# A change to a kernel

A Trainium2 kernel in Tile. Each change is traced through the code before it is run; then its result is given, and at the end why.

## The inputs

From the reference program:

~~~python
D_MODEL = 1024
BATCH = 1
SEQ = 512
DEPTH = 1
HEAD_DIM = 64
RWKV_HEADS = 8
RWKV_WIDTH = RWKV_HEADS * HEAD_DIM
ATT_Q_HEADS = 8
ATT_KV_HEADS = 2
ATT_GROUP = ATT_Q_HEADS // ATT_KV_HEADS
ATT_WIDTH = ATT_Q_HEADS * HEAD_DIM
KV_WIDTH = ATT_KV_HEADS * HEAD_DIM
WINDOW = 128
BLOCK = 128
DECAY_LORA = 32
ICLR_LORA = 32
GATE_LORA = 96
D_FF = 2816
N_BRANCH = 2
RMS_EPS = 1e-6
GN_EPS = 64e-5
RWKV_COLS = 3 * RWKV_WIDTH + DECAY_LORA + ICLR_LORA + GATE_LORA
ATT_COLS = ATT_WIDTH + 2 * KV_WIDTH
GATE_COLS = N_BRANCH * D_MODEL
IN_COLS = RWKV_COLS + ATT_COLS + GATE_COLS
kernel_name = "rwkv7_swa_sink_macaron_hybrid"
_first_inputs = setup_inputs
_narrow_inputs = setup_inputs
~~~

The reference program's inputs, by name, type and shape:

~~~text
x: float32 [1, 512, 1024]
ffn1_norm: float32 [1, 1024]
ffn1_w_gate: float32 [1, 1024, 2816]
ffn1_w_up: float32 [1, 1024, 2816]
ffn1_w_down: float32 [1, 2816, 1024]
mix_norm: float32 [1, 1024]
w_in: float32 [1, 1024, 4512]
rwkv_mu: float32 [1, 1696]
rwkv_w0: float32 [1, 512]
rwkv_w_lora_up: float32 [1, 32, 512]
rwkv_a0: float32 [1, 512]
rwkv_a_lora_up: float32 [1, 32, 512]
rwkv_g_lora_up: float32 [1, 96, 512]
rwkv_k_k: float32 [1, 512]
rwkv_k_a: float32 [1, 512]
rwkv_r_k: float32 [1, 8, 64]
rwkv_ln_w: float32 [1, 512]
rwkv_ln_b: float32 [1, 512]
attn_q_norm: float32 [1, 64]
attn_k_norm: float32 [1, 64]
attn_sinks: float32 [1, 8]
w_branch_rwkv: float32 [1, 512, 1024]
w_branch_attn: float32 [1, 512, 1024]
w_out: float32 [1, 1024, 1024]
ffn2_norm: float32 [1, 1024]
ffn2_w_gate: float32 [1, 1024, 2816]
ffn2_w_up: float32 [1, 1024, 2816]
ffn2_w_down: float32 [1, 2816, 1024]
final_norm: float32 [1, 1024]
~~~

## The kernel

This version passes the check below. Parts that the changes do not touch are left out, as marked.

~~~python
from contextlib import ExitStack, contextmanager
import concourse.bass as bass
import concourse.tile as tile
from concourse import mybir
from concourse._compat import with_exitstack
from concourse.masks import make_identity
F32 = mybir.dt.float32
F32R = mybir.dt.float32r
U8 = mybir.dt.uint8
AF = mybir.ActivationFunctionType
ALU = mybir.AluOpType
AX = mybir.AxisListType
P = 128
T = 512
RW = 512
D = 1024
KT = D // P
DFF = 2816
FT = DFF // P
GROUPS = ((0, 8), (8, 8), (16, 6))
PAIRS = (set(range(4, 22, 2)), set(range(0, 22, 2)))
SUMS = (1, 0, 1, 1)
HT = T // 2
EARLY = 8
SSQ = (0, 0, 1, 0, 1, 0, 1, 0)
FLUSH = {3: 0}
HD = 64
C = 64
NCH = T // C
NB = T // P
DECAY = 0.6065306597126334
RMS_EPS = 1e-6
GN_EPS = 64e-5
NEG = -1.0e30
PITCH = 4 * (16 * C + 16)
TINY = 1.0e-24
COL_R, COL_K, COL_V, COL_L = 0, 512, 1024, 1536
COL_Q, COL_AK, COL_AV, COL_GR, COL_GA = 1696, 2208, 2336, 2464, 3488
WU = 512
WB = {"a": (3, 3, 3), "b": (3, 3, 3)}
JOBS = ("k0 r0 v0 k1 r1 v1 K V q0 k2 r2 v2 q1 k3 r3 v3 q2 q3 "
        + " ".join([f"g{c}" for c in range(16)] + [f"b{c}" for c in range(8)])).split()
RATIO = 0.5
LUMP = 1280.0
XS = (1, 3, 5, 7)
LATE = 6
GEV = 0
AHEAD = 4
LOE = (1,)
WSUM = 1200.0
HOP = 900.0
class InOrder:
    def __init__(self, tc, engine):
        self.tc, self.engine = tc, engine
    def __getattr__(self, name):
        f = getattr(self.engine, name)
        return lambda *a, **k: self.tc.keep_in_program_order(f(*a, **k))
class Counted:
    def __init__(self, pe):
        self.pe, self.clock = pe, 0.0
    def matmul(self, out, lhsT, rhs, **k):
        self.pe.matmul(out, lhsT=lhsT, rhs=rhs, **k)
        self.clock += 4 * max(_free(lhsT) / 2, _free(rhs)) / 2.4
    def transpose(self, out, in_, ident):
        self.pe.transpose(out, in_, ident)
        self.clock += 2 * _free(in_) / 2.4
def interleave(lanes, pe, dense):
    ready = [0.0] * len(lanes)
    live = list(range(len(lanes)))
# ... lines 70 to 76 left out
        before = pe.clock
# ... lines 78 to 86 left out
def _free(a):
    n = 1
    for d in a.shape[1:]:
        n *= d
    return n
# ... lines 92 to 103 left out
):
    nc = tc.nc
    v, s, g, pe, dma = nc.vector, nc.scalar, nc.gpsimd, nc.tensor, nc.sync
    ALLP = slice(0, P)
    const = ctx.enter_context(tc.tile_pool(name="const", bufs=1))
    big = ctx.enter_context(tc.tile_pool(name="big", bufs=1))
    wpool = ctx.enter_context(tc.tile_pool(name="wpool", bufs=4))
    gp = ctx.enter_context(tc.tile_pool(name="gp", bufs=1))
    dram = ctx.enter_context(tc.tile_pool(name="dram", bufs=1, space=bass.MemoryType.DRAM))
    cur = {}
    ps = ctx.enter_context(tc.tile_pool(name="ps", bufs=4, space=bass.MemoryType.PSUM))
    def debug(name, ap):
        if dbg is not None and name in dbg:
            dma.dma_start(out=dbg[name], in_=ap)
    BUFS = {"g": 10, "w": 10, "t": 4, "hl": 4, "sm": 2, "fs": 2, "pt": 2, "AR": 3, "UV": 2, "GT": 2, "X": 2, "Zq": 2, "GI": 2,
            "bv": 2, "qn": 2, "S": 3, "tb": 2, "gt": 1, "xt": 3, "th": 4, "tl": 4, "rq": 2, "rd": 2, "Z": 2, "YT": 2, "W": 2, "h": 16, "wx": 6, "mg": 16, "o": 2}
    def slot(tag="g", shape=(P, T), dtype=F32, name=None):
        pool = gp if tag in ("g", "t", "hl", "sm", "fs", "gt") else cur["x" if tag in ("xt", "th", "tl", "wx") else "p"]
        return pool.tile(list(shape), dtype, tag=tag, name=name or tag, bufs=BUFS.get(tag, 1))
    @contextmanager
    def phase(name, which="p"):
        with tc.tile_pool(name=name, bufs=1) as p_:
            cur[which] = p_
            yield
    def psmm(st="a"):
        return ps.tile([P, T], F32, tag="mm" + st, name="mm", bufs=1)
    def pssm(st="a"):
        return ps.tile([P, T], F32, tag="sm" + st, name="sm", bufs=3)
    def load_raw(src, nk, nc_, st):
        raw = wpool.tile([P, WU], F32, tag="wr" + st, name="wr", bufs=WB[st][0])
        dma.dma_start(out=raw[:, :nk * nc_].rearrange("p (k c) -> p k c", c=nc_), in_=src)
        return raw
    def split_w(raw, nk, nc_, st, e=None):
        n = nk * nc_
        nb = WB[st]
        hi = wpool.tile([P, WU], F32R, tag="wh" + st, name="wh", bufs=nb[1])
        lo = wpool.tile([P, WU], F32R, tag="wl" + st, name="wl", bufs=nb[2])
        s.copy(out=hi[:, :n], in_=raw[:, :n])
        (e or v).tensor_tensor(out=lo[:, :n], in0=raw[:, :n], in1=hi[:, :n].bitcast(F32), op=ALU.subtract)
        return (hi[:, :n].rearrange("p (k c) -> p k c", c=nc_),
                lo[:, :n].rearrange("p (k c) -> p k c", c=nc_))
    def load_cols(w, c0, ncols, k0=0, k1=KT, st="a", raws=None, e=None):
        r = []
        view = None if raws else w.rearrange("(k p) c -> p k c", p=P)
        step = WU // ncols
        for k in range(k0, k1, step):
            n = min(step, k1 - k)
            raw = raws.pop(0) if raws else load_raw(view[:, k:k + n, c0:c0 + ncols], n, ncols, st)
            hi, lo = split_w(raw, n, ncols, st, e)
            r += [(hi[:, i, :], lo[:, i, :]) for i in range(n)]
        return r
    def mm3(acc, lhs, rhs, first=True, last=True):
        n = len(lhs)
        for k in range(n):
            (ah, al), (bh, bl) = lhs[k], rhs[k]
            pe.matmul(acc, lhsT=ah, rhs=bh, start=(first and k == 0), stop=False)
            pe.matmul(acc, lhsT=ah, rhs=bl, start=False, stop=False)
            pe.matmul(acc, lhsT=al, rhs=bh, start=False, stop=(last and k == n - 1))
    def split(src, hi, lo):
        s.copy(out=hi, in_=src)
        v.tensor_tensor(out=lo, in0=src, in1=hi.bitcast(F32), op=ALU.subtract)
    ident = const.tile([P, P], F32, name="ident")
    make_identity(nc, ident)
    ones = const.tile([P, P], F32, name="ones")
# ... lines 168 to 172 left out
    bones = const.tile([P, P], F32R, name="bones")
    g.tensor_copy(out=bones, in_=bones_)
    eps_rms = const.tile([P, 1], F32, name="eps_rms")
    g.memset(eps_rms, RMS_EPS)
    ffn1 = phase("ffn1"), phase("ffn1x", "x")
    for p_ in ffn1:
# ... lines 179 to 181 left out
    dma.dma_start(out=fn1[0:KT, :], in_=ffn1_norm[0].rearrange("(n p) -> n p", p=P))
    xtok = []
    first = {}
    def load_x(j):
        t_ = slot("xt", (P, NB, 2 * P))
        dma.dma_start(out=t_, in_=xv[:, :, j * 2 * P:(j + 1) * 2 * P])
        xtok.append(t_)
    def load_first(which, w, u, st):
        view = w.rearrange("(k p) c -> p k c", p=P)
        first.setdefault(which, []).append(load_raw(view[:, 4 * u:4 * u + 4, 0:P], 4, P, st))
# ... lines 192 to 201 left out
    fn1c = const.tile([P, KT], F32, name="fn1c")
    v.tensor_copy(out=fn1c, in_=vps[:, 0:KT])
    xT = [slot("g", name="xT") for k in range(KT)]
    x1d = dram.tile([D, T], F32, name="x1d")
    xh = [big.tile([P, T], F32R, name=f"xh{k}") for k in range(KT)]
    xl = [big.tile([P, T], F32R, name=f"xl{k}") for k in range(KT)]
    xhl = list(zip(xh, xl))
    rs = big.tile([P, T], F32, name="rs")
    def gain_split(k, src, gcol):
        a = s.activation(xh[k], src, AF.Copy, scale=gcol)
        return a, v.scalar_tensor_tensor(out=xl[k], in0=src, scalar=gcol, in1=xh[k].bitcast(F32),
                                         op0=ALU.mult, op1=ALU.subtract)
    ssq_acc = {}
    def ssq_add(k, src, e=None):
        sq = slot("t")
        s.activation(sq, src, AF.Square)
        if k == 0:
            ssq_acc["t"] = sq
        else:
            o = slot("t")
            e = e or (v if k in (1, 3, 5, 7) else g)
            e.tensor_tensor(out=o, in0=ssq_acc["t"], in1=sq, op=ALU.add)
            ssq_acc["t"] = o
    def newton(var, y0, o, tag="t", add=None):
        t_ = slot(tag)
        s.activation(t_, y0, AF.Square)
        if add is None:
            v.tensor_tensor(out=t_, in0=var, in1=t_, op=ALU.mult)
        else:
            v.scalar_tensor_tensor(out=t_, in0=var, scalar=add, in1=t_, op0=ALU.add, op1=ALU.mult)
        v.scalar_tensor_tensor(out=o, in0=t_, scalar=-3.0, in1=y0, op0=ALU.add, op1=ALU.mult)
    def rs_finish():
        p_ = pssm()
        pe.matmul(p_, lhsT=ones, rhs=ssq_acc["t"], start=True, stop=True)
        var = slot("t")
        s.activation(var, p_, AF.Identity, scale=1.0 / D, bias=eps_rms)
        y0 = slot("t")
        s.activation(y0, var, AF.Abs_reciprocal_sqrt)
        m_ = slot("t")
        newton(var, y0, m_)
        v.tensor_scalar(out=rs, in0=m_, scalar1=-0.5, scalar2=None, op0=ALU.mult)
    pe, v, s = (InOrder(tc, e) for e in (nc.tensor, nc.vector, nc.scalar))
    pgu = [pssm("a"), pssm("b")]
    wgu = [[], []]
    def first_split(j):
        wgu[j] += load_cols(None, 0, P, 0, 4, st="ab"[j], raws=first["gu"[j]])
    def first_mm(k):
        for j in (0, 1):
            mm3(pgu[j], wgu[j][k:k + 1], xhl[k:k + 1], first=(k == 0), last=(k + 1 == KT))
    def keep(k, p_):
        if k in XS:
            s.copy(out=xT[k], in_=p_)
        else:
            v.tensor_copy(out=xT[k], in_=p_)
    kept = []
    for k in range(KT):
        p_ = (psmm if k % 4 < 2 else pssm)("ab"[k % 2])
# ... lines 259 to 272 left out
    for k, p_ in kept:
# ... lines 274 to 282 left out
    rs_finish()
    def block_sums(x0, x1, g0, g1):
        a_ = slot("xt", (P, 4, HT))
        t_ = slot("xt", (P, 4, HT))
        lo_, hi_ = slice(0, HT), slice(HT, T)
        v.tensor_tensor(out=a_[:, 0, :], in0=x0[:, hi_], in1=x0[:, lo_], op=ALU.subtract)
        v.tensor_tensor(out=a_[:, 1, :], in0=x1[:, hi_], in1=x1[:, lo_], op=ALU.subtract)
        s.activation(a_[:, 2, :], x0[:, hi_], AF.Copy, scale=g0)
        s.activation(t_[:, 0, :], a_[:, 0, :], AF.Copy, scale=g0)
        for i, (b0, b1) in enumerate(((x1[:, hi_], t_[:, 0, :]), (x1[:, hi_], a_[:, 2, :]), (a_[:, 1, :], t_[:, 0, :]))):
            v.scalar_tensor_tensor(out=t_[:, 1 + i, :], in0=b0, scalar=g1, in1=b1, op0=ALU.mult, op1=ALU.subtract)
        h_ = slot("th", (P, 4, HT), F32R)
        l_ = slot("tl", (P, 4, HT), F32R)
        split(t_, h_, l_)
        return h_, l_
    tb, late, s1tag = [], [], ["g"]
    def flush(n=0):
        while len(late) > n:
            tb.append(block_sums(*late.pop(0)))
    def ffn_pair(ws, f):
        def b_(c):
            if c < 4:
                flush()
                return [(tb[j][0][:, c, :], tb[j][1][:, c, :]) for j in range(KT // 2)]
            k, t_ = {4: (0, 0), 5: (1, 0), 6: (1, 1)}[c]
            return [tuple(z[2 * j + k][:, t_ * HT:(t_ + 1) * HT] for z in (xh, xl)) for j in range(KT // 2)]
        raw = []
        for st, w in zip("ab", ws):
            w = w.rearrange("(j k p) c -> p j k c", p=P, k=2)
            q = {}
            for m in (0, 1):
                for k in (0, 1):
                    c = slice((f + m) * P, (f + m + 1) * P)
                    if m == 0:
                        q[m, k] = load_raw(w[:, :, k, c], KT // 2, P, st)
                    else:
                        q[m, k] = slot("wx", (P, WU))
                        dma.dma_start(out=q[m, k].rearrange("p (k c) -> p k c", c=P), in_=w[:, :, k, c])
            raw.append(q)
        def tt(e, o, a, b, op=ALU.add):
            e.tensor_tensor(out=o, in0=a, in1=b, op=op)
        def prod(which, c):
            o = pssm("ab"[cnt[0] % 2])
            cnt[0] += 1
            for j in (0, 1):
                mm3(o[:, j * HT:(j + 1) * HT], parts(which(j), j), b_(c))
            return o
        def parts(r, j):
            h_, l_ = split_w(r, KT // 2, P, "ab"[j])
            return [(h_[:, k, :], l_[:, k, :]) for k in range(KT // 2)]
        cnt = [0]
        E = [(v, g)[n] for n in SUMS]
        s1 = slot(s1tag[0], name="s1")
        p_ = prod(lambda j: raw[j][0, 0], 4)
        s.copy(out=s1, in_=p_)
        p_ = prod(lambda j: raw[j][0, 1], 5)
        x0 = slot("xt", (P, 2, T))
        tt(v, x0[:, 0], s1, p_)
        S = [slot("wx", (P, WU)) for _ in (0, 1)]
        for j in (0, 1):
            tt(E[0], S[j], raw[j][1, 0], raw[j][1, 1])
        p5 = prod(lambda j: S[j], 0)
        for j in (0, 1):
            tt(E[1], S[j], S[j], raw[j][0, 0], ALU.subtract)
        p_ = prod(lambda j: S[j], 1)
        tt(v, s1, s1, p_)
        for j in (0, 1):
            tt(E[2], raw[j][1, 0], raw[j][0, 0], raw[j][1, 0], ALU.subtract)
        p_ = prod(lambda j: raw[j][1, 0], 2)
        x1 = slot("xt", (P, 2, T))
        tt(v, x1[:, 0], s1, p_)
        tt(v, s1, s1, p5)
        tt(v, x1[:, 1], x1[:, 0], p5)
        p_ = prod(lambda j: raw[j][1, 1], 3)
        tt(v, x1[:, 0], x1[:, 0], p_, ALU.subtract)
        for j in (0, 1):
            tt(E[3], S[j], raw[j][0, 1], S[j], ALU.subtract)
        p_ = prod(lambda j: S[j], 6)
        tt(v, x0[:, 1], s1, p_)
        return x0, x1
    def ffn_h(wg, wu, f0, nf, pairs, ahead=None):
        hh = []
        def act(gate, up):
            sg = slot("t")
            sv = sg if len(gate.shape) == 2 else sg.rearrange("p (a c) -> p a c", a=2)
            v.tensor_tensor(out=sv, in0=gate, in1=rs if len(gate.shape) == 2 else rs.rearrange("p (a c) -> p a c", a=2),
                            op=ALU.mult)
            s.activation(sg, sg, AF.Silu)
            v.tensor_tensor(out=sv, in0=sv, in1=up, op=ALU.mult)
            h_ = slot("h", dtype=F32R)
            l_ = slot("h", dtype=F32R)
            split(sg, h_, l_)
            hh.append((h_, l_))
        for f in range(f0, f0 + nf):
            if f in FLUSH:
                flush(FLUSH[f])
            if f in pairs:
                for x_ in ffn_pair((wg, wu), f):
                    x_ = x_.rearrange("p t (m c) -> p t m c", m=2)
                    act(x_[:, :, 0, :], x_[:, :, 1, :])
                continue
            if f - 1 in pairs:
                continue
            pw = ahead.pop(0) if ahead else None
            if not pw:
                pw = [load_cols(wg, f * P, P), load_cols(wu, f * P, P, st="b")]
            if isinstance(pw[0], list):
                w, pw = pw, [pssm(), pssm("b")]
                for j in (0, 1):
                    mm3(pw[j], w[j], xhl)
            act(*pw)
        return hh
    rsh = slot("g", name="rsh")
    v.tensor_scalar(out=rsh, in0=rs, scalar1=0.5, scalar2=None, op0=ALU.mult)
    late += [(xT[j], xT[j + 1], fn1c[:, j:j + 1], fn1c[:, j + 1:j + 2]) for j in range(0, KT, 2)]
    for hi_, (f0, nf) in enumerate(GROUPS):
        hh = ffn_h(ffn1_w_gate[0], ffn1_w_up[0], f0, nf, PAIRS[0], [pgu, nextw] if hi_ == 0 else None)
        if hi_ == 0:
            later.close()
            cen = const.tile([P, HD], F32, name="cen")
            for h in (0, 1):
                v.tensor_scalar(out=cen[h * HD:(h + 1) * HD, :], in0=ident[h * HD:(h + 1) * HD, h * HD:(h + 1) * HD],
                                scalar1=-1.0 / HD, scalar2=None, op0=ALU.add)
            gmask = const.tile([P, 6, C], F32, name="gmask")
            g.memset(gmask, 1.0)
            for h in (0, 1):
                sl = gmask[h * HD:(h + 1) * HD]
                for a_, op_ in ((0, ALU.is_gt), (1, ALU.is_gt), (2, ALU.is_ge), (3, ALU.is_ge)):
                    g.affine_select(out=sl[:, a_, :], in_=sl[:, a_, :], compare_op=op_, fill=0.0,
                                    base=0, channel_multiplier=-1, pattern=[[1, C]])
            mcur = const.tile([P, P], F32, name="mcur")
            g.memset(mcur, 1.0)
            g.affine_select(out=mcur, in_=mcur, compare_op=ALU.is_ge, fill=0.0, base=0, channel_multiplier=-1,
                            pattern=[[1, P]])
            pprev = const.tile([P, P], U8, name="pprev")
            pf = slot("t")[:, 0:P]
            g.memset(pf, 1.0)
            g.affine_select(out=pf, in_=pf, compare_op=ALU.is_gt, fill=0.0, base=0, channel_multiplier=-1,
                            pattern=[[1, P]])
            v.tensor_copy(out=pprev, in_=pf)
            negs = const.tile([P, 1], F32, name="negs")
            g.memset(negs, NEG)
            smask = const.tile([P, NCH, C], F32, name="smask")
            g.memset(smask, 1.0)
            g.memset(smask[:, :, 0:1], 0.0)
            ctiny = const.tile([P, 1], F32, name="ctiny")
            g.memset(ctiny, -TINY)
            ctiny2 = const.tile([P, 1], F32, name="ctiny2")
            g.memset(ctiny2, TINY)
            eps_gn = const.tile([P, 1], F32, name="eps_gn")
# ... lines 433 to 437 left out
            def add_rows(name, ap, n):
                nonlocal pos
                g.dma_start(out=vin[pos:pos + n, 0:ap.shape[-1]], in_=ap)
                rows[name] = pos
                pos += n
# ... lines 443 to 458 left out
            NV = pos
            vps = pssm()
            pe.transpose(vps[:, 0:P], vin, ident)
            vec = const.tile([P, NV], F32, name="vec")
            v.tensor_copy(out=vec, in_=vps[:, 0:NV])
            def col(name, i=0):
                return vec[:, rows[name] + i:rows[name] + i + 1]
            mu0 = rows["mu"]
            omu = const.tile([P, 15], F32, name="omu")
            v.tensor_scalar(out=omu, in0=vec[:, mu0:mu0 + 15], scalar1=-1.0, scalar2=1.0, op0=ALU.mult, op1=ALU.add)
            hkk = const.tile([P, 4], F32, name="hkk")
            v.tensor_scalar(out=hkk, in0=vec[:, rows["k_k"]:rows["k_k"] + 4], scalar1=0.5, scalar2=None, op0=ALU.mult)
            omka = const.tile([P, 4], F32, name="omka")
            v.tensor_scalar(out=omka, in0=vec[:, rows["k_a"]:rows["k_a"] + 4], scalar1=-1.0, scalar2=1.0,
                            op0=ALU.mult, op1=ALU.add)
            hlnw = const.tile([P, 4], F32, name="hlnw")
            v.tensor_scalar(out=hlnw, in0=vec[:, rows["ln_w"]:rows["ln_w"] + 4], scalar1=-0.5, scalar2=None, op0=ALU.mult)
            qkg = const.tile([P, 2], F32, name="qkg")
            v.tensor_tensor(out=qkg[:, 0:1], in0=col("qn"), in1=col("kn"), op=ALU.mult)
            v.tensor_scalar(out=qkg[:, 1:2], in0=qkg[:, 0:1], scalar1=-0.5 * HD ** -0.5, scalar2=None, op0=ALU.mult)
            sink = const.tile([P, 8], F32, name="sink")
            g.dma_start(out=sink, in_=attn_sinks.partition_broadcast(P) if len(attn_sinks.shape) == 1
                        else attn_sinks[0].partition_broadcast(P))
        for k in range(KT):
            pd = psmm("ab"[k % 2])
            mm3(pd, load_cols(ffn1_w_down[0], k * P, P, f0, f0 + nf, st="ab"[k % 2]), hh)
            t_ = slot("t")
            v.tensor_tensor(out=t_, in0=pd, in1=rsh, op=ALU.mult)
            v.tensor_tensor(out=xT[k], in0=xT[k], in1=t_, op=ALU.add)
            if hi_ == len(GROUPS) - 1:
                gain_split(k, xT[k], col("mix_norm", k))
                ssq_add(k, xT[k])
                dma.dma_start(out=x1d[k * P:(k + 1) * P, :], in_=xT[k])
                debug(f"x1_{k}", xT[k])
    for p_ in ffn1[::-1]:
        p_.__exit__(None, None, None)
    rs_finish()
    win = w_in[0]
    def evac_shift(p_, mi, o, n=P):
        pt = slot("pt", (P, T + 4))
        g.memset(pt[:, 0:1], 0.0)
        v.tensor_tensor(out=pt[:n, 1:T + 1], in0=p_[:n], in1=rs[:n], op=ALU.mult)
        s.activation(o[:n], pt[:n, 1:T + 1], AF.Copy, scale=omu[:n, mi:mi + 1])
        v.scalar_tensor_tensor(out=o[:n], in0=pt[:n, 0:T], scalar=vec[:n, mu0 + mi:mu0 + mi + 1],
                               in1=o[:n], op0=ALU.mult, op1=ALU.add)
        return o
    mix1 = phase("mix1")
    mix1.__enter__()
    rsc = slot("rsc", (P, 2, NB))
    prs = pssm("b")
    for b in range(NB):
        pe.transpose(prs[:, b * P:(b + 1) * P], rs[:, b * P:(b + 1) * P], ident)
    prv = prs.rearrange("p (b c) -> p b c", c=P)[:, :, 0]
    v.tensor_copy(out=rsc[:, 0, :], in_=prv)
    s.activation(rsc[:, 1, :], prv, AF.Square, scale=HD ** -0.5)
    lor = [slot("GT", (P, 5, T), name="lor") for _ in (0, 1)]
    wlo, glo, l0, l1 = (lor[0][:, a, :] for a in range(4))
# ... lines 516 to 521 left out
    lod = dram.tile([3, RW, T], F32, name="lod")
    raw = load_raw(win.rearrange("(k p) c -> p k c", p=P)[:, :, COL_L:COL_L + HD], KT, HD, "a")
    lw = []
    for u in (0, 1):
        hi, lo = (wpool.tile([P, WU], F32R, tag=t_, name=t_, bufs=WB["a"][1]) for t_ in ("wha", "wla"))
# ... lines 527 to 547 left out
    gd = dram.tile([2 * D, T], F32, name="gd")
    COLS = {"k": COL_K, "r": COL_R, "v": COL_V, "q": COL_Q, "K": COL_AK, "V": COL_AV, "g": COL_GR, "b": 0}
    SHIFT = {"k": 4, "r": 0, "v": 8}
# ... lines 551 to 581 left out
    def next_job():
        for n, what in enumerate(jobs):
            c, i = what[0], int(what[1:] or 0)
            if c == "b" and not yas or c in SHIFT and i > begun["p"] + 1 or c == "q" and i > begun["a"] + 1:
                continue
            return jobs.pop(n)
        return None
    def dense_stream():
        ahead = []
        count = 0
# ... lines 592 to 620 left out
    def load_yas():
        for i in range(4):
            o = slot("t")
            dma.dma_start(out=o, in_=yd_[(4 + i) * P:(5 + i) * P, :])
            h_, l_ = (slot("w", dtype=F32R, name="yas") for _ in (0, 1))
            split(o, h_, l_)
            yas.append((h_, l_))
# ... lines 628 to 630 left out
    def need(*whats):
        while not all(w_ in done for w_ in whats):
            yield 300.0
# ... lines 634 to 653 left out
    gis = [dram.tile([2 * NCH * PITCH], F32, name="gi", bufs=2) for _ in (0, 1)]
    for a in gis:
        a = a[:].rearrange("(p c) -> p c", p=P)
        dma.dma_start(out=a[:, 0:T], in_=zero)
        dma.dma_start(out=a[:, T:], in_=zero[:, 0:a.shape[1] - T])
    def head_sums(x_, sx="a"):
        hi = slot("t", dtype=F32R, name="hi")
        s.copy(out=hi, in_=x_)
        lo = slot("t", dtype=F32R, name="lo")
        v.tensor_tensor(out=lo, in0=x_, in1=hi.bitcast(F32), op=ALU.subtract)
        yield WSUM
        o = pssm(sx)
        pe.matmul(o, lhsT=bones, rhs=hi, start=True, stop=False)
        pe.matmul(o, lhsT=bones, rhs=lo, start=False, stop=True)
        sp.clock += 430.0
        return o
    def lod_load(kind, i):
        o = slot("g")
        dma.dma_start(out=o, in_=lod[kind, i * P:(i + 1) * P, :])
        return o
    yd_ = dram.tile([D, T], F32, name="yd_")
    def prep(i):
# ... lines 676 to 678 left out
        sg = lod_load(0, i)
        av = lod_load(1, i)
        AR = slot("AR", (P, NCH, 2, C))
# ... lines 682 to 693 left out
        s.activation(E1, sg, AF.Exp, scale=-DECAY)
        s.activation(E2, dc, AF.Exp, scale=-DECAY)
        s.activation(E3, dc, AF.Exp, scale=DECAY)
# ... lines 697 to 700 left out
        s.activation(sq, km, AF.Square, scale=col("k_k", i))
# ... lines 702 to 708 left out
        newton(var, y0, m_, add=TINY)
# ... lines 710 to 714 left out
        BK = slot("BK", (P, NCH, 2, C))
        HS = (slice(0, HD), slice(HD, P))
# ... lines 717 to 720 left out
        s.activation(av, av, AF.Identity, scale=col("k_a", i), bias=omka[:, i:i + 1])
# ... lines 722 to 729 left out
        GT = slot("GT", (P, NCH // 2, 2, 6, C))
# ... lines 731 to 744 left out
        UV = slot("UV", (P, NCH, 2, C))
        s.copy(out=UV[HD:P, :, 0, :], in_=c3(pvv)[HD:P])
        v.tensor_copy(out=UV[0:HD, :, 1, :], in_=c3(pvv)[0:HD])
        st[i] = dict(AR=AR, GT=GT, UV=UV, q=q)
# ... lines 749 to 751 left out
        bv = slot("bv")
# ... lines 753 to 755 left out
    def blocks(t, b, i, j):
        base = t[:, i * b:(i + 1) * b, j * b:(j + 1) * b]
        ap = [list(q_) for q_ in base.ap]
        return bass.AP(tensor=base.tensor, offset=base.offset, ap=[ap[0], [2 * b * 17, 8 // b], ap[1], ap[2]])
    def bmm(o, a_, b_, pr, n, b, r=None):
        r = r or b
        np_ = o.shape[0]
        pv_ = pr[0:np_, 0:n * r * b * b].rearrange("p (m s c u) -> p m s c u", m=n, s=r, c=b)
        sh = [np_, r, b, b]
        for m in range(n):
            v.tensor_tensor(out=pv_[:, m], in0=a_[:, m].unsqueeze(2).broadcast_to(sh),
                            in1=b_[:, m].rearrange("p u c -> p c u").unsqueeze(1).broadcast_to(sh), op=ALU.mult)
        v.tensor_reduce(out=o, in_=pv_, axis=AX.X, op=ALU.add)
    def solve(i, st):
        GT = st["GT"]
        GI = slot("GI", (P, NCH, C))
        U = slot("U", (HD, 16, 16))
        Y = slot("Y", (HD, 16, 16))
# ... lines 774 to 777 left out
        tm = dram.tile([2 * NCH * PITCH], F32, name="tm", bufs=2)
        yd = dram.tile([HD, 256], F32, name="yd", bufs=2)
        gi = gis[i % 2]
        def mats(a, h):
            return a[h * NCH * PITCH:(h + 1) * NCH * PITCH].rearrange("(n z) -> n z", z=PITCH)[:, 0:C * C].rearrange(
                "n (s c) -> s n c", c=C)
        def diag(a, b, n, off):
            a = a[:].rearrange("(m z) -> m z", z=PITCH * b // C)[0:n]
            ap = [list(q_) for q_ in a.ap]
            return bass.AP(tensor=a.tensor, offset=a.offset + off, ap=[ap[0], [C, 16], [1, 16]])
# ... lines 788 to 790 left out
        dma.dma_start(out=U, in_=diag(tm, 16, HD, 0))
# ... lines 792 to 796 left out
        for b in (2, 4, 8):
            pr = slot("pr", (P, 512))
            V = slot("V", (HD, 64))[:, 0:8 * b].rearrange("p (m s c) -> p m s c", s=b, c=b)
# ... lines 800 to 802 left out
        dma.dma_start(out=yd, in_=Yf)
# ... lines 804 to 808 left out
        dma.dma_start(out=diag(gi, 16, HD, 0), in_=Y)
        yield 4500.0
        pr = slot("pr", (P, 512))
        W, X = slot("W", (P, 1, 4, 16)), slot("W", (P, 1, 4, 16))
        for o, a_, b_ in ((W, Y0, U1), (X, W, Y1)):
# ... lines 814 to 823 left out
    def wkv(i, sx):
# ... lines 825 to 827 left out
        HS = (slice(0, HD), slice(HD, P))
        OS = (slice(HD, P), slice(0, HD))
# ... lines 830 to 857 left out
        for n in range(NCH):
# ... lines 859 to 865 left out
            X = slot("X", (P, C))
# ... lines 867 to 902 left out
        dma.dma_start(out=gl, in_=lod[2, i * P:(i + 1) * P, :])
# ... lines 904 to 908 left out
        s.activation(var, pv_, AF.Identity, scale=1.0 / HD, bias=eps_gn)
# ... lines 910 to 917 left out
        v.tensor_tensor(out=ysb, in0=ysb, in1=st[i]["bv"], op=ALU.add)
# ... lines 919 to 924 left out
    def qk_norm(x_, gcol, o):
        sq = slot("w", name="tb")
        s.activation(sq, x_, AF.Square)
        yield 1000.0
        pss = yield from head_sums(sq, "b")
        yield 500.0
        var = slot("w", name="tb")
        s.activation(var, pss, AF.Identity, scale=1.0 / HD, bias=eps_rms)
        y0 = slot("w", name="tb")
        s.activation(y0, var, AF.Abs_reciprocal_sqrt)
        newton(var, y0, y0, "w")
        v.scalar_tensor_tensor(out=o, in0=x_, scalar=gcol, in1=y0, op0=ALU.mult, op1=ALU.mult)
# ... lines 937 to 960 left out
        rq = slot("rq", (P, 4, NB, 2))
# ... lines 962 to 972 left out
    def att(i):
        yield from att_q(i)
        (qn, rq), (kd, vtv) = qs_[i], kvs[0]
        kv = i // 2
        po = pssm("b")
        for h in (0, 1):
            hq = 2 * i + h
            hs = slice(h * HD, (h + 1) * HD)
            S = slot("w", name="S")
# ... lines 982 to 1031 left out
        dma.dma_start(out=yd_[(4 + i) * P:(5 + i) * P, :], in_=o)
        debug(f"ya{i}", o)
        yield 0.0
    st = [None] * 4
    kvs, qs_ = [], []
    def lane_p(j):
        for i in (j, j + 2):
            while i > 1 and st[i - 1] is None:
                yield 300.0
            yield from prep(i)
            yield from solve(i, st[i])
    def lane_w(j):
        for i in (j, j + 2):
            yield from wkv(i, "ab"[j])
    def lane_a():
        yield from att_kv()
        for i in range(4):
            yield from att(i)
        yield 3000.0
        load_yas()
        yield 3000.0
    interleave([lane_w(0), lane_w(1), lane_p(0), lane_p(1), lane_a()], sp, dense)
    for _ in dense:
# ... lines 1055 to 1062 left out
    ffn2x = phase("ffn2x", "x")
# ... lines 1064 to 1067 left out
        mg = []
# ... lines 1069 to 1081 left out
        acc = [[slot("g", name="acc") for _ in (0, 1)] for b in range(NB)]
# ... lines 1083 to 1104 left out
    prc = pssm()
    for b in range(NB):
        pe.transpose(prc[:, b * P:(b + 1) * P], rs[:, b * P:(b + 1) * P], ident)
    rcol = const.tile([P, NB], F32, name="rcol")
    v.tensor_scalar(out=rcol, in0=prc.rearrange("p (b c) -> p b c", c=P)[:, :, 0], scalar1=0.5, scalar2=None,
                    op0=ALU.mult)
    ffn2 = phase("ffn2")
    ffn2.__enter__()
    fs = const.tile([P, NB, 8], F32, name="fs")
    ov = out[0].rearrange("(b p) d -> p b d", p=P)
    for hi_, (f0, nf) in enumerate(GROUPS):
        hh = ffn_h(ffn2_w_gate[0], ffn2_w_up[0], f0, nf, PAIRS[1])
        if hi_ == len(GROUPS) - 1:
            fnb = [slot("wx", name="fnb") for _ in (0, 1)]
            for j in (0, 1):
                s.dma_start(out=fnb[j], in_=final_norm[0, j * 512:(j + 1) * 512].partition_broadcast(P))
        for dh in (0, 1):
            wd = []
            for f in range(nf):
                wd += load_cols(ffn2_w_down[0], dh * 512, 512, f0 + f, f0 + f + 1, st="ab"[f % 2])
            pds = ([psmm(), psmm("b"), pssm(), pssm("b")] if dh == 0
                   else [pssm(), pssm("b"), pssm(), pssm("b")])
            end = hi_ == len(GROUPS) - 1 and dh == 1
            nt = 6 if end else 0
            def down(f, b):
                bs = slice(b * P, (b + 1) * P)
                mm3(pds[b], [(a[:, bs], c[:, bs]) for a, c in hh[f:f + 1]], wd[f:f + 1],
                    first=(f == 0), last=(f + 1 == nf))
            for f in range(nf - nt):
                for b in range(NB):
                    down(f, b)
            for b in range(NB):
                for f in range(nf - nt, nf):
                    down(f, b)
                a_ = acc[b][dh]
                v.scalar_tensor_tensor(out=a_, in0=pds[b], scalar=rcol[:, b:b + 1], in1=a_, op0=ALU.mult, op1=ALU.add)
                if hi_ == len(GROUPS) - 1 and dh == 0:
                    j_ = slot("t")
                    s.activation(j_, a_, AF.Square, scale=1.0 / 32, accum_out=fs[:, b, 0:1])
                    v.tensor_scalar(out=fs[:, b, 1:2], in0=fs[:, b, 0:1], scalar1=RMS_EPS, scalar2=None, op0=ALU.add)
                    v.tensor_tensor(out=a_, in0=a_, in1=fnb[0], op=ALU.mult)
                if end:
                    m0, m1, y0, va, t0, t1, r_ = (fs[:, b, j:j + 1] for j in range(1, 8))
                    j_ = slot("t")
                    s.activation(j_, a_, AF.Square, scale=1.0 / 32, accum_out=m1)
                    s.activation(y0, m1, AF.Abs_reciprocal_sqrt, bias=m0)
                    v.tensor_tensor(out=va, in0=m1, in1=m0, op=ALU.add)
                    v.tensor_scalar(out=t0, in0=y0, scalar1=y0, scalar2=va, op0=ALU.mult, op1=ALU.mult)
                    v.tensor_scalar(out=t1, in0=t0, scalar1=-0.5, scalar2=1.5, op0=ALU.mult, op1=ALU.add)
                    v.tensor_tensor(out=r_, in0=t1, in1=y0, op=ALU.mult)
                    s.activation(acc[b][0], acc[b][0], AF.Copy, scale=r_)
# ... lines 1156 to 1160 left out
_INS = ["x", "ffn1_norm", "ffn1_w_gate", "ffn1_w_up", "ffn1_w_down", "mix_norm", "w_in", "rwkv_mu", "rwkv_w0",
# ... lines 1162 to 1164 left out
_OUTS = [((1, 512, 1024), "float32")]
def kernel(**inputs):
# ... lines 1167 to 1173 left out
    for name in _INS:
        a = _np.ascontiguousarray(inputs[name])
        arrays[f"in_{name}_dram"] = a
        args.append(nc.dram_tensor(f"in_{name}_dram", a.shape, _mybir.dt.from_np(a.dtype), kind="ExternalInput").ap())
    for i, (shape, dtype) in enumerate(_OUTS):
        dt = _mybir.dt.from_np(_np.dtype(dtype))
        args.append(nc.dram_tensor(f"out_{i}_dram", shape, dt, kind="ExternalOutput").ap())
# ... lines 1181 to 1186 left out
~~~

## The check

Each version is built for the chip and then run in the instruction-level simulator with its race detector on. The run must end, and the outputs must be finite and agree with the reference within bounds. A version can fail by a data race, a semaphore race, a deadlock, NaN or inf, wrong values, a read of memory that it has not written, or a refusal by the build. The simulator fills memory that was never written with NaN and refuses most reads of bytes that still belong to an earlier tile. Tile gives a tile its slot at its first write; tiles of one tag take their slots in the order in which the code first writes them, while other ready work may be reordered; a deadlock over slots is found when the kernel is built.

## Change 1, to the kernel above

~~~diff
--- before.py
+++ after.py
@@ -17,7 +17,10 @@
 KT = D // P
 DFF = 2816
 FT = DFF // P
-GROUPS = ((0, 8), (8, 8), (16, 6))
+GROUPS = ((0, 6), (6, 6), (12, 6), (18, 4))
+DOWN = (((0,), (0,), (0,), (0,)), ((0,), (0,), (0,), (0,)))
+HSUMS = (1, 1, 1, 1)
+DMUL = 1
 PAIRS = (set(range(4, 22, 2)), set(range(0, 22, 2)))
 SUMS = (1, 0, 1, 1)
 HT = T // 2
@@ -116,9 +119,9 @@
         if dbg is not None and name in dbg:
             dma.dma_start(out=dbg[name], in_=ap)
     BUFS = {"g": 10, "w": 10, "t": 4, "hl": 4, "sm": 2, "fs": 2, "pt": 2, "AR": 3, "UV": 2, "GT": 2, "X": 2, "Zq": 2, "GI": 2,
-            "bv": 2, "qn": 2, "S": 3, "tb": 2, "gt": 1, "xt": 3, "th": 4, "tl": 4, "rq": 2, "rd": 2, "Z": 2, "YT": 2, "W": 2, "h": 16, "wx": 6, "mg": 16, "o": 2}
+            "bv": 2, "qn": 2, "S": 3, "tb": 2, "gt": 1, "xt": 3, "th": 4, "tl": 4, "rq": 2, "rd": 2, "Z": 2, "YT": 2, "W": 2, "h": 12, "hh": 3, "hm": 3, "wx": 6, "mg": 16, "o": 2}
     def slot(tag="g", shape=(P, T), dtype=F32, name=None):
-        pool = gp if tag in ("g", "t", "hl", "sm", "fs", "gt") else cur["x" if tag in ("xt", "th", "tl", "wx") else "p"]
+        pool = gp if tag in ("g", "t", "hl", "sm", "fs") else cur["x" if tag in ("xt", "th", "tl", "wx") else "p"]
         return pool.tile(list(shape), dtype, tag=tag, name=name or tag, bufs=BUFS.get(tag, 1))
     @contextmanager
     def phase(name, which="p"):
@@ -299,69 +302,81 @@
     def flush(n=0):
         while len(late) > n:
             tb.append(block_sums(*late.pop(0)))
-    def ffn_pair(ws, f):
-        def b_(c):
-            if c < 4:
-                flush()
-                return [(tb[j][0][:, c, :], tb[j][1][:, c, :]) for j in range(KT // 2)]
-            k, t_ = {4: (0, 0), 5: (1, 0), 6: (1, 1)}[c]
-            return [tuple(z[2 * j + k][:, t_ * HT:(t_ + 1) * HT] for z in (xh, xl)) for j in range(KT // 2)]
-        raw = []
-        for st, w in zip("ab", ws):
-            w = w.rearrange("(j k p) c -> p j k c", p=P, k=2)
-            q = {}
-            for m in (0, 1):
-                for k in (0, 1):
-                    c = slice((f + m) * P, (f + m + 1) * P)
-                    if m == 0:
-                        q[m, k] = load_raw(w[:, :, k, c], KT // 2, P, st)
-                    else:
-                        q[m, k] = slot("wx", (P, WU))
-                        dma.dma_start(out=q[m, k].rearrange("p (k c) -> p k c", c=P), in_=w[:, :, k, c])
-            raw.append(q)
+    def wx_load(src, st, m):
+        if m == 0:
+            return load_raw(src, src.shape[1], src.shape[2], st)
+        o = slot("wx", (P, WU))
+        dma.dma_start(out=o[:, :src.shape[1] * src.shape[2]].rearrange("p (k c) -> p k c", c=src.shape[2]), in_=src)
+        return o
+    def winograd(load, shapes, prod):
+        J = (0, 1)
+        n = [a * b for a, b in shapes]
+        raw = [{(m, k): load(j, m, k) for m in J for k in J} for j in J]
+        count = [0]
         def tt(e, o, a, b, op=ALU.add):
             e.tensor_tensor(out=o, in0=a, in1=b, op=op)
-        def prod(which, c):
-            o = pssm("ab"[cnt[0] % 2])
-            cnt[0] += 1
-            for j in (0, 1):
-                mm3(o[:, j * HT:(j + 1) * HT], parts(which(j), j), b_(c))
+        def sums(e, outs, a, b, op=ALU.add):
+            for j in J:
+                tt((v, g)[e], outs[j][:, :n[j]], a(j)[:, :n[j]], b(j)[:, :n[j]], op)
+        def pr(which, c):
+            o = pssm("ab"[count[0] % 2])
+            count[0] += 1
+            prod(o, [split_w(which(j), *shapes[j], "ab"[j]) for j in J], c)
             return o
-        def parts(r, j):
-            h_, l_ = split_w(r, KT // 2, P, "ab"[j])
-            return [(h_[:, k, :], l_[:, k, :]) for k in range(KT // 2)]
-        cnt = [0]
-        E = [(v, g)[n] for n in SUMS]
         s1 = slot(s1tag[0], name="s1")
-        p_ = prod(lambda j: raw[j][0, 0], 4)
+        p_ = pr(lambda j: raw[j][0, 0], 4)
         s.copy(out=s1, in_=p_)
-        p_ = prod(lambda j: raw[j][0, 1], 5)
+        p_ = pr(lambda j: raw[j][0, 1], 5)
         x0 = slot("xt", (P, 2, T))
         tt(v, x0[:, 0], s1, p_)
-        S = [slot("wx", (P, WU)) for _ in (0, 1)]
-        for j in (0, 1):
-            tt(E[0], S[j], raw[j][1, 0], raw[j][1, 1])
-        p5 = prod(lambda j: S[j], 0)
-        for j in (0, 1):
-            tt(E[1], S[j], S[j], raw[j][0, 0], ALU.subtract)
-        p_ = prod(lambda j: S[j], 1)
+        S = [slot("wx", (P, WU)) for _ in J]
+        sums(SUMS[0], S, lambda j: raw[j][1, 0], lambda j: raw[j][1, 1])
+        p5 = pr(lambda j: S[j], 0)
+        sums(SUMS[1], S, lambda j: S[j], lambda j: raw[j][0, 0], ALU.subtract)
+        p_ = pr(lambda j: S[j], 1)
         tt(v, s1, s1, p_)
-        for j in (0, 1):
-            tt(E[2], raw[j][1, 0], raw[j][0, 0], raw[j][1, 0], ALU.subtract)
-        p_ = prod(lambda j: raw[j][1, 0], 2)
+        S3 = [raw[j][1, 0] for j in J]
+        sums(SUMS[2], S3, lambda j: raw[j][0, 0], lambda j: S3[j], ALU.subtract)
+        p_ = pr(lambda j: S3[j], 2)
         x1 = slot("xt", (P, 2, T))
         tt(v, x1[:, 0], s1, p_)
         tt(v, s1, s1, p5)
         tt(v, x1[:, 1], x1[:, 0], p5)
-        p_ = prod(lambda j: raw[j][1, 1], 3)
+        p_ = pr(lambda j: raw[j][1, 1], 3)
         tt(v, x1[:, 0], x1[:, 0], p_, ALU.subtract)
-        for j in (0, 1):
-            tt(E[3], S[j], raw[j][0, 1], S[j], ALU.subtract)
-        p_ = prod(lambda j: S[j], 6)
+        sums(SUMS[3], S, lambda j: raw[j][0, 1], lambda j: S[j], ALU.subtract)
+        p_ = pr(lambda j: S[j], 6)
         tt(v, x0[:, 1], s1, p_)
         return x0, x1
-    def ffn_h(wg, wu, f0, nf, pairs, ahead=None):
-        hh = []
+    def block(z, sums_, c):
+        if c < 4:
+            return [tuple(t_[:, c, :] for t_ in a) for a in sums_]
+        k, t_ = {4: (0, 0), 5: (1, 0), 6: (1, 1)}[c]
+        return [tuple(a[:, t_ * HT:(t_ + 1) * HT] for a in z[j + k]) for j in range(0, len(z), 2)]
+    def tiles(w):
+        return [[a[:, k, :] for a in w] for k in range(w[0].shape[1])]
+    def ffn_pair(ws, f):
+        def load(j, m, k):
+            c = slice((f + m) * P, (f + m + 1) * P)
+            return wx_load(ws[j].rearrange("(j k p) c -> p j k c", p=P, k=2)[:, :, k, c], "ab"[j], m)
+        def prod(o, w, c):
+            if c < 4:
+                flush()
+            for j in (0, 1):
+                mm3(o[:, j * HT:(j + 1) * HT], tiles(w[j]), block(xhl, tb, c))
+        return winograd(load, [(KT // 2, P)] * 2, prod)
+    def hidden_sums(x0, x1):
+        t_ = slot("xt", (P, 4, HT))
+        lo_, hi_ = slice(0, HT), slice(HT, T)
+        for i, (a, b) in enumerate(((x0[:, hi_], x0[:, lo_]), (x1[:, hi_], t_[:, 0, :]), (x1[:, hi_], x0[:, hi_]),
+                                    (t_[:, 1, :], x1[:, lo_]))):
+            (v, g)[HSUMS[i]].tensor_tensor(out=t_[:, i, :], in0=a, in1=b, op=ALU.subtract)
+        h_ = slot("hh", (P, 4, HT), F32R)
+        l_ = slot("hm", (P, 4, HT), F32R)
+        split(t_, h_, l_)
+        return h_, l_
+    def ffn_h(wg, wu, f0, nf, pairs, ahead=None, sums_=False):
+        hh, hs, raw_ = [], [], []
         def act(gate, up):
             sg = slot("t")
             sv = sg if len(gate.shape) == 2 else sg.rearrange("p (a c) -> p a c", a=2)
@@ -373,6 +388,10 @@
             l_ = slot("h", dtype=F32R)
             split(sg, h_, l_)
             hh.append((h_, l_))
+            raw_.append(sg)
+            if sums_ and len(raw_) == 2:
+                hs.append(hidden_sums(*raw_))
+                raw_.clear()
         for f in range(f0, f0 + nf):
             if f in FLUSH:
                 flush(FLUSH[f])
@@ -391,29 +410,18 @@
                 for j in (0, 1):
                     mm3(pw[j], w[j], xhl)
             act(*pw)
-        return hh
+        return hh, hs
     rsh = slot("g", name="rsh")
     v.tensor_scalar(out=rsh, in0=rs, scalar1=0.5, scalar2=None, op0=ALU.mult)
     late += [(xT[j], xT[j + 1], fn1c[:, j:j + 1], fn1c[:, j + 1:j + 2]) for j in range(0, KT, 2)]
     for hi_, (f0, nf) in enumerate(GROUPS):
-        hh = ffn_h(ffn1_w_gate[0], ffn1_w_up[0], f0, nf, PAIRS[0], [pgu, nextw] if hi_ == 0 else None)
+        hh, hs = ffn_h(ffn1_w_gate[0], ffn1_w_up[0], f0, nf, PAIRS[0], [pgu, nextw] if hi_ == 0 else None, DOWN[0][hi_])
         if hi_ == 0:
             later.close()
             cen = const.tile([P, HD], F32, name="cen")
             for h in (0, 1):
                 v.tensor_scalar(out=cen[h * HD:(h + 1) * HD, :], in0=ident[h * HD:(h + 1) * HD, h * HD:(h + 1) * HD],
                                 scalar1=-1.0 / HD, scalar2=None, op0=ALU.add)
-            gmask = const.tile([P, 6, C], F32, name="gmask")
-            g.memset(gmask, 1.0)
-            for h in (0, 1):
-                sl = gmask[h * HD:(h + 1) * HD]
-                for a_, op_ in ((0, ALU.is_gt), (1, ALU.is_gt), (2, ALU.is_ge), (3, ALU.is_ge)):
-                    g.affine_select(out=sl[:, a_, :], in_=sl[:, a_, :], compare_op=op_, fill=0.0,
-                                    base=0, channel_multiplier=-1, pattern=[[1, C]])
-            mcur = const.tile([P, P], F32, name="mcur")
-            g.memset(mcur, 1.0)
-            g.affine_select(out=mcur, in_=mcur, compare_op=ALU.is_ge, fill=0.0, base=0, channel_multiplier=-1,
-                            pattern=[[1, P]])
             pprev = const.tile([P, P], U8, name="pprev")
             pf = slot("t")[:, 0:P]
             g.memset(pf, 1.0)
@@ -422,9 +430,6 @@
             v.tensor_copy(out=pprev, in_=pf)
             negs = const.tile([P, 1], F32, name="negs")
             g.memset(negs, NEG)
-            smask = const.tile([P, NCH, C], F32, name="smask")
-            g.memset(smask, 1.0)
-            g.memset(smask[:, :, 0:1], 0.0)
             ctiny = const.tile([P, 1], F32, name="ctiny")
             g.memset(ctiny, -TINY)
             ctiny2 = const.tile([P, 1], F32, name="ctiny2")
@@ -479,17 +484,34 @@
             sink = const.tile([P, 8], F32, name="sink")
             g.dma_start(out=sink, in_=attn_sinks.partition_broadcast(P) if len(attn_sinks.shape) == 1
                         else attn_sinks[0].partition_broadcast(P))
-        for k in range(KT):
-            pd = psmm("ab"[k % 2])
-            mm3(pd, load_cols(ffn1_w_down[0], k * P, P, f0, f0 + nf, st="ab"[k % 2]), hh)
+        def down_done(k, y):
             t_ = slot("t")
-            v.tensor_tensor(out=t_, in0=pd, in1=rsh, op=ALU.mult)
+            tv, xv_, rv = (a.rearrange("p (t c) -> p t c", t=2) if len(y.shape) == 3 else a for a in (t_, xT[k], rsh))
+            (v if len(y.shape) == 2 else (v, g)[DMUL]).tensor_tensor(out=tv, in0=y, in1=rv, op=ALU.mult)
             v.tensor_tensor(out=xT[k], in0=xT[k], in1=t_, op=ALU.add)
             if hi_ == len(GROUPS) - 1:
                 gain_split(k, xT[k], col("mix_norm", k))
                 ssq_add(k, xT[k])
                 dma.dma_start(out=x1d[k * P:(k + 1) * P, :], in_=xT[k])
                 debug(f"x1_{k}", xT[k])
+        for d in (0, 1):
+            if d in DOWN[0][hi_]:
+                def load(j, m, k):
+                    c = slice((4 * d + 2 * j + m) * P, (4 * d + 2 * j + m + 1) * P)
+                    w = ffn1_w_down[0][f0 * P:(f0 + nf) * P].rearrange("(j k p) c -> p j k c", p=P, k=2)
+                    return wx_load(w[:, :, k, c], "ab"[j], m)
+                def prod(o, w, c):
+                    for j in (0, 1):
+                        mm3(o[:, j * HT:(j + 1) * HT], tiles(w[j]), block(hh, hs, c))
+                ys_ = winograd(load, [(nf // 2, P)] * 2, prod)
+                for j in (0, 1):
+                    for m in (0, 1):
+                        down_done(4 * d + 2 * j + m, ys_[m][:, :, j * HT:(j + 1) * HT])
+                continue
+            for k in range(4 * d, 4 * d + 4):
+                pd = psmm("ab"[k % 2])
+                mm3(pd, load_cols(ffn1_w_down[0], k * P, P, f0, f0 + nf, st="ab"[k % 2]), hh)
+                down_done(k, pd)
     for p_ in ffn1[::-1]:
         p_.__exit__(None, None, None)
     rs_finish()
@@ -504,6 +526,20 @@
         return o
     mix1 = phase("mix1")
     mix1.__enter__()
+    gmask = cur["p"].tile([P, 6, C], F32, name="gmask")
+    g.memset(gmask, 1.0)
+    for h in (0, 1):
+        sl = gmask[h * HD:(h + 1) * HD]
+        for a_, op_ in ((0, ALU.is_gt), (1, ALU.is_gt), (2, ALU.is_ge), (3, ALU.is_ge)):
+            g.affine_select(out=sl[:, a_, :], in_=sl[:, a_, :], compare_op=op_, fill=0.0,
+                            base=0, channel_multiplier=-1, pattern=[[1, C]])
+    mcur = cur["p"].tile([P, P], F32, name="mcur")
+    g.memset(mcur, 1.0)
+    g.affine_select(out=mcur, in_=mcur, compare_op=ALU.is_ge, fill=0.0, base=0, channel_multiplier=-1,
+                    pattern=[[1, P]])
+    smask = cur["p"].tile([P, NCH, C], F32, name="smask")
+    g.memset(smask, 1.0)
+    g.memset(smask[:, :, 0:1], 0.0)
     rsc = slot("rsc", (P, 2, NB))
     prs = pssm("b")
     for b in range(NB):
@@ -1112,20 +1148,46 @@
     ffn2.__enter__()
     fs = const.tile([P, NB, 8], F32, name="fs")
     ov = out[0].rearrange("(b p) d -> p b d", p=P)
+    def half_norm(b):
+        a_ = acc[b][0]
+        j_ = slot("t")
+        s.activation(j_, a_, AF.Square, scale=1.0 / 32, accum_out=fs[:, b, 0:1])
+        v.tensor_scalar(out=fs[:, b, 1:2], in0=fs[:, b, 0:1], scalar1=RMS_EPS, scalar2=None, op0=ALU.add)
+        v.tensor_tensor(out=a_, in0=a_, in1=fnb[0], op=ALU.mult)
     for hi_, (f0, nf) in enumerate(GROUPS):
-        hh = ffn_h(ffn2_w_gate[0], ffn2_w_up[0], f0, nf, PAIRS[1])
+        hh, hs = ffn_h(ffn2_w_gate[0], ffn2_w_up[0], f0, nf, PAIRS[1], sums_=DOWN[1][hi_])
         if hi_ == len(GROUPS) - 1:
             fnb = [slot("wx", name="fnb") for _ in (0, 1)]
             for j in (0, 1):
                 s.dma_start(out=fnb[j], in_=final_norm[0, j * 512:(j + 1) * 512].partition_broadcast(P))
         for dh in (0, 1):
+            if dh in DOWN[1][hi_]:
+                cuts = (0, (nf // 2 + 1) // 2, nf // 2)
+                def load(q, m, k):
+                    c = slice(dh * 512 + m * 256, dh * 512 + (m + 1) * 256)
+                    w = ffn2_w_down[0][f0 * P:(f0 + nf) * P].rearrange("(j k p) c -> p j k c", p=P, k=2)
+                    return wx_load(w[:, cuts[q]:cuts[q + 1], k, c], "ab"[q], m)
+                def prod(o, w, c):
+                    h_ = block(hh, hs, c)
+                    for b in (0, 1):
+                        mm3(o[:, b * 256:(b + 1) * 256], [[a[:, b * P:(b + 1) * P] for a in z] for z in h_],
+                            tiles(w[0]) + tiles(w[1]))
+                ys_ = winograd(load, [(cuts[q + 1] - cuts[q], 256) for q in (0, 1)], prod)
+                for b in range(NB):
+                    for m in (0, 1):
+                        a_ = acc[b][dh][:, m * 256:(m + 1) * 256]
+                        v.scalar_tensor_tensor(out=a_, in0=ys_[m][:, b // 2, (b % 2) * 256:(b % 2 + 1) * 256],
+                                               scalar=rcol[:, b:b + 1], in1=a_, op0=ALU.mult, op1=ALU.add)
+                    if hi_ == len(GROUPS) - 1 and dh == 0:
+                        half_norm(b)
+                continue
             wd = []
             for f in range(nf):
                 wd += load_cols(ffn2_w_down[0], dh * 512, 512, f0 + f, f0 + f + 1, st="ab"[f % 2])
             pds = ([psmm(), psmm("b"), pssm(), pssm("b")] if dh == 0
                    else [pssm(), pssm("b"), pssm(), pssm("b")])
             end = hi_ == len(GROUPS) - 1 and dh == 1
-            nt = 6 if end else 0
+            nt = min(6, nf) if end else 0
             def down(f, b):
                 bs = slice(b * P, (b + 1) * P)
                 mm3(pds[b], [(a[:, bs], c[:, bs]) for a, c in hh[f:f + 1]], wd[f:f + 1],
@@ -1139,10 +1201,7 @@
                 a_ = acc[b][dh]
                 v.scalar_tensor_tensor(out=a_, in0=pds[b], scalar=rcol[:, b:b + 1], in1=a_, op0=ALU.mult, op1=ALU.add)
                 if hi_ == len(GROUPS) - 1 and dh == 0:
-                    j_ = slot("t")
-                    s.activation(j_, a_, AF.Square, scale=1.0 / 32, accum_out=fs[:, b, 0:1])
-                    v.tensor_scalar(out=fs[:, b, 1:2], in0=fs[:, b, 0:1], scalar1=RMS_EPS, scalar2=None, op0=ALU.add)
-                    v.tensor_tensor(out=a_, in0=a_, in1=fnb[0], op=ALU.mult)
+                    half_norm(b)
                 if end:
                     m0, m1, y0, va, t0, t1, r_ = (fs[:, b, j:j + 1] for j in range(1, 8))
                     j_ = slot("t")
~~~

### Trace

1. The diff, hunk by hunk.
   - Constants: `GROUPS` becomes 6, 6, 6, 4. `DOWN`, `HSUMS` and `DMUL` are new.
   - `BUFS`: "h" 16 to 12, "hh" 3 and "hm" 3 new, "wx" stays 6. "gt" moves from `gp` to the phase pool.
   - `ffn_pair` is recast as `winograd(load, shapes, prod)` with `wx_load`, `block`, `tiles`. Tags: wr, wh, wl, wx, xt, s1 and PSUM "sm".
   - `hidden_sums` is new (tags xt, hh, hm). `ffn_h` returns `hh, hs`.
   - `gmask`, `mcur` and `smask` move to the mix1 pool.
   - ffn1 down: half `d` = 0 through `winograd`, half 1 as before, with `down_done`.
   - ffn2 down: `dh` = 0 through `winograd`, `dh` = 1 as before. `half_norm` is factored out and `nt = min(6, nf)`.

2. Does the generic `winograd` still compute the old pair product? With A(m,k) the weights and B(k,t) the activations: A00·B00 goes to `s1`, and A01·B10 added gives C00. S = A10+A11 meets B01−B00 and gives `p5`. S−A00 meets B11−B01+B00. A00−A10 meets B11−B01. A11 meets the fourth sum, which is subtracted. A01−S meets B11. These are the seven products of the old code in the same order, and `SUMS` picks the same engines. `tiles` returns one hi/lo pair per k, so `mm3` unpacks correctly.

3. Are the hidden sums right? `hidden_sums` writes t0 = x0hi−x0lo, t1 = x1hi−t0, t2 = x1hi−x0hi, t3 = t1−x1lo. `block_sums` gives the same four, apart from gains. Its inputs are `sg` tiles in token order, since the view `"p (a c) -> p a c"` puts token half t at column t·256. Act calls come in order f = 0, 1, ..., so `raw_` closes on (0,1), (2,3), (4,5), and `z[j + k]` pairs the same tiles. GpSimd reads and writes only SBUF here, which the PSUM page of the Trainium skill requires.

4. Slots of the hidden tiles. A group of 6 writes 12 "h" tiles and 3 each of "hh" and "hm", exactly their bufs. The next group's first write follows the downs that read them. "xt": x0, x1, then t_ make 3, and both x tiles are read by the two `act` calls before t_ is needed. "t": two `sg` tiles are live at the sums, against 4. No shortage shows.

5. ffn1 down, nf = 6. `w[:, :, k, c]` is (128, 3, 128), or 384 columns of a 512-column tile, and `sums` cuts at `:n[j]`, so no unwritten column is read. Column tile 4d+2j+m is both loaded and passed to `down_done`. The y there is an SBUF "xt" view of (128, 2, 256), legal for `g`. k runs 0, 1, 2, 3 and then 4 to 7, so `ssq_add` starts at k = 0. With nf = 4 the shapes are (2, 128). The wx count is 4 from `wx_load(..., m=1)` plus 2 for `S`, making 6 of 6, with no other wx tile held there in the printed code.

6. ffn2 down shapes. nf = 6: `cuts` = (0, 2, 3), tiles (2, 256) and (1, 256), 512 and 256 columns. `tiles(w[0]) + tiles(w[1])` has length 3, as has `h_`. nf = 4: cuts (0, 1, 2), lengths 2 and 2. Each `o` gets two 256-column groups one after the other in one bank. The second `start` clears bits after the first group has finished, which is harmless by the PSUM page. `ys_[m][:, b // 2, (b % 2) * 256:...]` matches token block b. Values are right if it runs.

7. PSUM in `winograd`: "sma" takes products 4, 0, 2, 6. Product 0 (`p5`) stays live through `tt(v, x1[:, 1], x1[:, 0], p5)`. At most three of 3 are held before product 6, and product 4 is freed by the copy. This closes as before.

8. Slots of "wx" in ffn2's last group, hi_ = 3, f0 = 18, nf = 4. `ffn_h` ends with its pair tiles read. Then `fnb = [slot("wx", name="fnb") for _ in (0, 1)]` is written by `s.dma_start`: slots used 2. `DOWN[1][3]` is (0,), so `dh` = 0 enters `winograd`. Its `raw` loads, for j = 0, 1 and k = 0, 1 with m = 1, each call `slot("wx", (P, WU))`: 4 more, slots used 6. Next `S = [slot("wx", (P, WU)) for _ in J]` is first written by `sums(SUMS[0], S, raw[j][1, 0], raw[j][1, 1])`. Can any of the six be released by then?
   - `raw[j][1, 0]` is an input of this very write, then of `sums(SUMS[2], S3, ...)` and product 2, which come after products 0 and 1 made from `S`.
   - `raw[j][1, 1]` is an input of this write and of product 3, later still.
   - `fnb[0]` is read in `half_norm(b)`, called after `winograd` has returned, on `acc` values accumulated from `ys_`. Those need `S`.
   - `fnb[1]` is not read in the printed lines; its likely reader is left out. If it were free, it would serve `S[0]`, so the cycle is certain only with `fnb[1]` held too.

9. Could reordering help? First writes of one tag keep code order, so `fnb` takes its slots before the raws and `S`. Eight tiles have overlapping lives in a tag of six. With `fnb[1]` held too, `S` waits for a slot whose release waits for results of `S`: a cycle on every schedule. In the older code `fnb` came after the last `ffn_pair` and the down loop took no wx tile, so the overlap is new.

10. Remaining places. For `dh` = 1, `nt` = 4 gives `range(0)`, then f = 0..3 per b with `first` at f = 0. The masks now sit in mix1, written before `prep` and the lanes that presumably read them; the deciding lines in prep, solve, wkv and att are left out. Space grows by 24 KiB for hh and hm less 8 KiB for h, the 4 KiB of masks and whatever "gt" held. The total cannot be formed, because several phase tiles are hidden, so a refusal for space remains a lesser possibility.

11. Weighing: the arithmetic and indices hold. The wx cycle of steps 8 and 9 is likely from the printed lines, and slot deadlocks are found when the kernel is built. A space refusal is only possible. The forecast is a deadlock over the "wx" slots in the last ffn2 group.

Verdict before the run: it deadlocks (chance of passing: 4 in 100).

### Result

The version deadlocked.

~~~text
DeadlockException: Deadlock detected!
Tile wr_14014 (needed by I-14015, InstDMACopy from kernel.py::137) is waiting for a slot of tag 'wra' of pool 'wpool' (bufs=3); all of that tag's slots are held by wr_13794, wr_13796, wr_14002.
Tile wr_14020 (needed by I-14021, InstDMACopy from kernel.py::137) is waiting for a slot of tag 'wrb' of pool 'wpool' (bufs=3); all of that tag's slots are held by wr_13802, wr_13804, wr_14008.
Tile wx_13856 (needed by I-13858, InstTensorTensor from kernel.py::317) is waiting for a slot of tag 'wx' (without tag= or offset=, a tile's tag is its name) of pool 'ffn2x' (bufs=6); all of that tag's slots are held by fnb_13790, fnb_13791, wx_13798, wx_13800, wx_13806, wx_13808.
If the tiles on a line above must be live at the same time, raise bufs= for their tag or give some of them another tag.
  line 1240, in kernel: with _tile.TileContext(nc) as tc:
~~~

## Trying a fix

Step 8 found it: wx_13856 is `S[0]`, and the six "wx" slots are held by fnb_13790, fnb_13791 and the four raws. The "wra" and "wrb" lines follow from it. `fnb` must take its slots after `winograd`; loading it at the first `half_norm` serves both paths.

~~~diff
--- before.py
+++ after.py
@@ -1149,5 +1149,10 @@
     fs = const.tile([P, NB, 8], F32, name="fs")
     ov = out[0].rearrange("(b p) d -> p b d", p=P)
+    fnb = []
     def half_norm(b):
+        if not fnb:
+            fnb.extend([slot("wx", name="fnb") for _ in (0, 1)])
+            for j in (0, 1):
+                s.dma_start(out=fnb[j], in_=final_norm[0, j * 512:(j + 1) * 512].partition_broadcast(P))
         a_ = acc[b][0]
         j_ = slot("t")
@@ -1157,8 +1162,4 @@
     for hi_, (f0, nf) in enumerate(GROUPS):
         hh, hs = ffn_h(ffn2_w_gate[0], ffn2_w_up[0], f0, nf, PAIRS[1], sums_=DOWN[1][hi_])
-        if hi_ == len(GROUPS) - 1:
-            fnb = [slot("wx", name="fnb") for _ in (0, 1)]
-            for j in (0, 1):
-                s.dma_start(out=fnb[j], in_=final_norm[0, j * 512:(j + 1) * 512].partition_broadcast(P))
         for dh in (0, 1):
             if dh in DOWN[1][hi_]:
~~~

The last `winograd` now needs four raws and two `S` tiles, six of six. The `fnb` writes come after all readers of those tiles in code order, so their wait ends, and the `dh` = 1 path takes no further "wx" slot. No space is added. A fault hidden until now, in values or in left-out readers of the moved masks, is the remaining risk; the printed arithmetic speaks against one. Chance of passing: 83 in 100.

The patched version passed the check.

The run confirms that `fnb` can take its two "wx" slots after `winograd`, and that no second fault lay behind for this check; the patched version was not run on a chip. The patch cures the fault and keeps the whole change. It gives up an early start: the two `fnb` loads can no longer begin before the last `winograd`, since they wait for "wx" slots that its tiles must release first. The word "must" in the try is too strong: more `bufs` for "wx" or another tag for `fnb`, which the message offers, would also break the cycle if the space allows.

## Why change 1 failed

The check's statement of Tile's slot rule decides the case: a tile takes its slot at its first write, and tiles of one tag are first written in code order. A tile written earlier whose last use needs results of a later one cannot give its slot to that later one.

On a chip. The build stops while the instructions are being ordered, so no program exists and nothing reaches a chip.

The trace in hindsight. The forecast of a deadlock was right. Step 8 decided it, with 2 + 4 + 2 = 8 tiles against six slots, and step 9 closed the cycle. Step 1 lists "s1" among the tags; the tile of that name takes its tag from `s1tag[0]`, which is "g" in ffn1, and the verdict did not rest on it.

Step 10's sizes hold on recount: 24 KiB for "hh" and "hm", 8 KiB less for "h", 4 KiB of masks. Its doubt about space is settled, since the patched version keeps all of these sizes and passes. That pass also agrees with steps 2 to 7, as far as the simulator shows; it tested the hunks together, none of them alone.

Steps 8 and 10 leaned on left-out lines: the reader of `fnb[1]` and the readers of the masks. The step 10 total stayed open because phase tiles are hidden.

To carry over. When a change makes a new stage draw temporaries from an existing tag, list the tiles of that tag first written before it whose last use has to wait for that stage, and add them to the stage's own peak against `bufs`.
